# A change to a kernel

A Trainium2 kernel in raw Bass. Each change is traced through the code before it is run; then its result is given, and at the end why.

## The inputs

From the reference program:

~~~python
D_MODEL = 1024
BATCH = 1
SEQ = 1024
DEPTH = 1
CHUNK = 64
Q_BLOCK = 128
D_PLE = 256
D_MIX = D_MODEL
RET_WIDTH = D_MIX // 2
RET_HEADS = 4
RET_HEAD_DIM = RET_WIDTH // RET_HEADS
MLA_HEADS = 4
MLA_NOPE_DIM = 128
MLA_ROPE_DIM = 64
MLA_V_DIM = (D_MIX - RET_WIDTH) // MLA_HEADS
MLA_QK_DIM = MLA_NOPE_DIM + MLA_ROPE_DIM
Q_LORA = 256
KV_LORA = 128
D_FF = -(-8 * D_MODEL // (3 * 256)) * 256
ROPE_BASE = 10000.0
RMS_EPS = 1e-6
GN_EPS = 1e-5
IN_SIZES = (RET_WIDTH, RET_WIDTH, RET_WIDTH, RET_WIDTH, Q_LORA, KV_LORA, MLA_ROPE_DIM)
IN_COLS = sum(IN_SIZES)
IN_SPLITS = tuple(int(v) for v in np.cumsum(IN_SIZES)[:-1])
kernel_name = "hybrid_retention_mla_block"
_drawn_inputs = setup_inputs
def setup_inputs(seed: int = 0) -> dict:
    key = jax.random.key(seed)
    ks = jax.random.split(key, 20)
    f32 = jnp.float32
    def w(k, shape, fan_in):
        return jax.random.normal(k, shape, f32) * (fan_in ** -0.5)
    def gain(k, shape):
        return 1.0 + 0.02 * jax.random.normal(k, shape, f32)
    start = jax.random.randint(ks[2], (BATCH, 1), 0, 4096, dtype=jnp.int32)
    positions = (start + jnp.arange(SEQ, dtype=jnp.int32)[None, :]).astype(jnp.int32)
    return {
        "x": jax.random.normal(ks[0], (BATCH, SEQ, D_MODEL), f32),
        "p": jax.random.normal(ks[1], (DEPTH, BATCH, SEQ, D_PLE), f32),
        "positions": positions,
        "mix_norm_g": gain(ks[3], (DEPTH, D_MODEL)),
        "w_in": w(ks[4], (DEPTH, D_MODEL, IN_COLS), D_MODEL),
        "q_norm_g": gain(ks[5], (DEPTH, Q_LORA)),
        "w_uq": w(ks[6], (DEPTH, Q_LORA, MLA_HEADS * MLA_QK_DIM), Q_LORA),
        "kv_norm_g": gain(ks[7], (DEPTH, KV_LORA)),
        "w_ukv": w(ks[8], (DEPTH, KV_LORA, MLA_HEADS * (MLA_NOPE_DIM + MLA_V_DIM)), KV_LORA),
        "w_o": w(ks[9], (DEPTH, D_MIX, D_MODEL), D_MIX),
        "ffn_norm_g": gain(ks[10], (DEPTH, D_MODEL)),
        "w_ffn_gate": w(ks[11], (DEPTH, D_MODEL, D_FF), D_MODEL),
        "w_ffn_up": w(ks[12], (DEPTH, D_MODEL, D_FF), D_MODEL),
        "w_ffn_down": w(ks[13], (DEPTH, D_FF, D_MODEL), D_FF),
        "ple_norm_g": gain(ks[14], (DEPTH, D_MODEL)),
        "w_ple_gate": w(ks[15], (DEPTH, D_MODEL, D_MODEL), D_MODEL),
        "w_ple_proj": w(ks[16], (DEPTH, D_PLE, D_MODEL), D_PLE),
        "final_norm_g": gain(ks[17], (D_MODEL,)),
    }
def setup_inputs(seed=0):
    import zlib
    import numpy as np
    out = dict(_drawn_inputs(seed))
    spreads = {}
    factors = {'mix_norm_g': 3.549,
     'q_norm_g': 8.0,
     'kv_norm_g': 8.0,
     'ffn_norm_g': 4.538,
     'ple_norm_g': 8.0,
     'final_norm_g': 2.872}
    for name, (base, spread) in spreads.items():
        noise = np.random.default_rng([zlib.crc32(name.encode()), seed]).standard_normal(out[name].shape)
        drawn = base * np.exp(spread * noise) if base else spread * noise
        out[name] = __import__('jax').numpy.asarray(drawn.astype(out[name].dtype))
    for name, factor in factors.items():
        out[name] = (out[name] * factor).astype(out[name].dtype)
    return out
~~~

## The kernel

This version passes the check below. Parts that the changes do not touch are left out, as marked.

~~~python
from contextlib import ExitStack
import numpy as np
import concourse.bass as bass
from concourse import mybir
F32 = mybir.dt.float32
F32R = mybir.dt.float32r
I32 = mybir.dt.int32
ALU = mybir.AluOpType
ACT = mybir.ActivationFunctionType
AXX = mybir.AxisListType.X
P = 128
S = 1024
# ... lines 13 to 56 left out
def build(nc, t_in, out):
    ctx = ExitStack()
    with ctx:
# ... lines 60 to 80 left out
        PS = ctx.enter_context(nc.psum_tensor("PS", [P, 8, HALF], F32))
# ... lines 82 to 91 left out
        def bank(b, n=HALF):
# ... lines 93 to 118 left out
        def raw(m):
            return RAW[:, (m % 4) * 1024:(m % 4) * 1024 + 1024]
# ... lines 121 to 130 left out
        def granule_hi(e, g, c, m):
            a = g * 8192 + c * 1024
            split_hi(e, m, WF[:, a:a + 1024], raw(m))
        def granule_lo(e, g, c, m):
            a = g * 8192 + c * 1024
            split_lo(e, m, WF[:, a + 4096:a + 5120], WF[:, a:a + 1024], raw(m))
# ... lines 137 to 195 left out
        def sp_1(e):
# ... lines 197 to 201 left out
            for m in range(4):
                e.dma_start(raw(m)[:, 0:2 * MLA_IN].rearrange("p (k n) -> p k n", k=2),
# ... lines 204 to 237 left out
        def act_1(e):
# ... lines 239 to 244 left out
            for c in range(4):
                arrived(e, c)
                mixed_hi(GK, 0, c, raw(c), MLA_IN)
# ... lines 248 to 250 left out
            for t in range(T):
# ... lines 252 to 256 left out
                if t >= 4:
                    arrived(e, M_RET + t - 4)
                    e.wait_ge(s_rawb[t - 4], 16)
                    mixed_hi(GK, 1, t - 4, raw(t))
# ... lines 261 to 302 left out
        def dve_1(e):
            def weights_lo(g, c, n=HALF):
                m = g * M_RET + c
                e.wait_ge(w_hi, m + 1)
                mixed_lo(GK, g, c, raw(m), n)
# ... lines 308 to 382 left out
        def sp_out_weights(e, half, m0):
            w = t_in["w_o"].rearrange("(k p) n -> p k n", p=P)
            for c in range(4):
                e.wait_ge(w_lo, m0 + c - 3)
                for k in range(2):
                    e.dma_start(raw(m0 + c)[:, k * HALF:(k + 1) * HALF],
# ... lines 389 to 908 left out
        r_t, r_alo = sem("r_t"), sem("r_alo")
        s_d = [sem(f"s_d{i}") for i in range(4)]
        d_hi, d_lo, f_down, f_added = sem("d_hi"), sem("d_lo"), sem("f_down"), sem("f_added")
# ... lines 912 to 915 left out
        def t_raw(name, p):
            if name == "T1":
                return tmp(p * HALF, HALF)
            return RAW[:, p * HALF:(p + 1) * HALF] if name == "T4" else {"T2": T_RAW2, "T3": T_RAW3}[name]
# ... lines 920 to 925 left out
        B_HALF = {"B11": (0, 0), "B21": (1, 0), "B12": (0, 1), "B22": (1, 1), "T1": (0, 1)}
# ... lines 927 to 934 left out
        PRODUCTS = {"A11": "B11", "A12": "B21", "S4": "B22", "A22": "T4", "S1": "T1", "S2": "T2", "S3": "T3"}
        ORDER = ("A11", "S1", "S2", "A12", "S3", "S4", "A22")
        def upto(j, name):
            return 7 * j + ORDER.index(name) + 1
# ... lines 939 to 1051 left out
        def act_4(e):
# ... lines 1053 to 1071 left out
            def t_hi(p):
                for n, name in ((2, "T2"), (4, "T3")):
# ... lines 1074 to 1098 left out
            for p in range(4):
                e.wait_ge(f_t, 4 * p + 1)
                e.wait_ge(f_prod, 3)
                nc.scalar.copy(pair_cols("T1", 0, p), as_k(t_raw("T1", p))).then_inc(f_t_hi, 1)
# ... lines 1103 to 1116 left out
        def dve_4(e):
# ... lines 1118 to 1129 left out
            def t_sums(p):
# ... lines 1131 to 1135 left out
                nc.vector.tensor_tensor(t_raw("T1", p), T_RAW3, bank(0), ALU.subtract).then_inc(f_t, 1)
# ... lines 1137 to 1140 left out
                nc.vector.tensor_tensor(t_raw("T2", p), bank(3), t_raw("T1", p), ALU.subtract).then_inc(f_t, 1)
                e.wait_ge(f_t, 4 * p + 2)
                nc.vector.tensor_tensor(t_raw("T4", p), bank(1), t_raw("T2", p), ALU.subtract).then_inc(f_t, 1)
                nc.vector.tensor_tensor(t_raw("T3", p), bank(3), T_RAW3, ALU.subtract).then_inc(f_t, 1)
# ... lines 1145 to 1180 left out
            t_sums(3)
            weight_lo(e, 1, "A22")
            z_hidden(e, 0)
            weight_lo(e, 1, "S1")
            weight_lo(e, 1, "S2")
            for p in range(4):
                late_lo("T1", 8 + p + 1, p)
            z_hidden(e, 1)
            weight_lo(e, 1, "S3")
            weight_lo(e, 1, "S4")
            for p in range(4):
                late_lo("T4", 12 + p + 1, p)
        def pool_4(e):
            def t_rest(p):
                for n, name in enumerate(("T2", "T3")):
                    e.wait_ge(f_t_hi, 2 * p + n + 1)
                    if n == 0:
                        e.wait_ge(f_t, 4 * p + 3)
                    nc.gpsimd.tensor_tensor(pair_cols(name, 1, p), as_k(t_raw(name, p)),
                                            pair_cols(name, 0, p).bitcast(F32), ALU.subtract).then_inc(f_t_lo, 1)
            for i in range(T):
                norm_rstd(e, n_ffn, i, 48)
                if i >= 4 and i % 2 == 0:
                    t_rest(i // 2 - 2)
            t_rest(2)
            e.wait_ge(n_ffn.normed, T)
            e.wait_ge(s_g[1], 32)
            sums(e, 1, (1, 2))
            t_rest(3)
            e.wait_ge(f_t_lo, 8)
            sums(e, 1, (3, 4))
        def sums(e, j, which):
            g0, g1, u0, u1 = (raw_gu(j, c * HALF) for c in range(4))
            s1, s2, s3, s4 = S_RAW
            for n in which:
                if j >= 2:
                    e.wait_ge(f_w_lo, upto(j - 1, f"S{n}"))
                    e.wait_ge(f_s, 4 * (j - 1))
                if n == 1:
                    nc.gpsimd.tensor_tensor(s1, u0, u1, ALU.add).then_inc(f_s, 1)
                if n == 2:
                    e.wait_ge(f_s, 4 * j - 3)
                    nc.gpsimd.tensor_tensor(s2, s1, g0, ALU.subtract).then_inc(f_s, 1)
                if n == 3:
                    nc.gpsimd.tensor_tensor(s3, g0, u0, ALU.subtract).then_inc(f_s, 1)
                if n == 4:
                    e.wait_ge(f_s, 4 * j - 2)
                    nc.gpsimd.tensor_tensor(s4, g1, s2, ALU.subtract).then_inc(f_s, 1)
        def weight_hi(e, j, name):
            if name[0] == "S":
                e.wait_ge(f_s, 4 * (j - 1) + int(name[1]))
            if j == 1:
                e.wait_ge(o_done, 2 * T)
                e.wait_ge(s_g[1], 32)
            else:
                e.wait_ge(f_prod, upto(j - 1, name))
            nc.scalar.copy(part(name, 0), part_raw(j, name)).then_inc(f_w_hi, 1)
        def split_upto(j, name):
            return 7 * j + (SPLIT_1 if j == 1 else ORDER).index(name) + 1
        SPLIT_1 = ("A11", "A12", "A22", "S1", "S2", "S3", "S4")
        def weight_lo(e, j, name):
            e.wait_ge(f_w_hi, split_upto(j, name))
            nc.vector.tensor_tensor(part(name, 1), part_raw(j, name), part(name, 0).bitcast(F32),
                                    ALU.subtract).then_inc(f_w_lo, 1)
        def sp_5(e):
            e.wait_ge(f_t14_lo, 8)
            sp_gate_up(e, 2)
            for j in range(1, NB):
                e.wait_ge(f_w_lo, 7 * (j + 1))
                e.wait_ge(f_s, 4 * j)
                if j + 2 < NB:
                    sp_gate_up(e, j + 2)
                elif j == NB - 2:
                    sp_moving(e, 0, (0, 1))
                else:
                    sp_moving(e, 0, (2, 3))
                    sp_rows(e, 0)
                    sp_rows(e, 1)
                    sp_rows(e, 2)
                sp_store(e, j)
# ... lines 1261 to 1275 stand in the diff
            def store(op, src, done):
                e.dma_start(HID[op, i], src).then_inc(done, 16)
            if i == PAIRS - 1:
                e.wait_ge(f_h1, j + 1)
                store(2 if j % 2 else 3, h1, s_rows)
                if j % 2:
                    sp_rows(e, 3)
                e.wait_ge(f_h0, j + 1)
                store(1 if j % 2 else 0, h0, s_rows)
                if j % 2:
                    sp_rows(e, 4)
                return
            if j % 2 == 0:
                return
            e.wait_ge(f_h0, j)
            e.wait_ge(f_h1, j)
            store(0, hidden(j - 1)[0], s_rows)
            e.wait_ge(f_h1, j + 1)
            store(2, h1, s_rows)
            e.wait_ge(f_h0, j + 1)
            store(1, h0, s_rows)
            for n, (op, src) in enumerate(((3, HS1), (5, hidden(j - 1)[1]), (4, HS2), (6, HS4))):
                e.wait_ge(f_hs, 4 * i + n + 1)
                store(op, src, s_row_sums)
        def pe_block(e, j):
            def strassen(name, dst, first):
                e.wait_ge(f_w_lo, split_upto(j, name))
                for k in range(4):
                    w_h, w_l = (part(name, y)[:, k * P:k * P + P] for y in range(2))
                    m_h, m_l = (moving(PRODUCTS[name], y)[:, k, :] for y in range(2))
                    nc.tensor.matmul(dst, w_h, m_h, start=(first and k == 0), stop=False, skip_group_check=True)
                    nc.tensor.matmul(dst, w_h, m_l, start=False, stop=False, skip_group_check=True)
                    last = nc.tensor.matmul(dst, w_l, m_h, start=False, stop=(k == 3), skip_group_check=True)
                last.then_inc(f_prod, 1)
            x, y, a = bank(bank_x(j)), bank(bank_e(j)), bank(bank_a(j))
            for name in ORDER:
                if name == "A11":
                    if j == 1:
                        e.wait_ge(f_t, 4 * 4)
                        e.wait_ge(f_b_lo, 2 * T)
                    if j >= 2:
                        e.wait_ge(f_h0, j - 1)
                    if j == 2:
                        e.wait_ge(f_h1, 1)
                    strassen(name, x, True)
                if name == "S1":
                    if j == 1:
                        e.wait_ge(f_t14_lo, 4)
                    if j >= 2:
                        e.wait_ge(f_silu1, j - 1)
                    strassen(name, y, True)
                if name == "S2":
                    if j == 1:
                        e.wait_ge(f_t_lo, 7)
                    e.wait_ge(f_dup, j)
                    strassen(name, x, False)
                if name == "A12":
                    e.wait_ge(f_dup, j)
                    strassen(name, a, False)
                if name == "S3":
                    if j == 1:
                        e.wait_ge(f_t_lo, 8)
                    e.wait_ge(f_u4, j)
                    strassen(name, x, False)
                if name == "S4":
                    strassen(name, y, False)
                if name == "A22":
                    if j == 1:
                        e.wait_ge(f_t14_lo, 8)
                    e.wait_ge(f_c22, j)
                    strassen(name, x, False)
        def first_product(e, j):
            e.wait_ge(f_prod, upto(j, "A11"))
            if j == 1:
                e.wait_ge(f_h1, 1)
            if j >= 2:
                e.wait_ge(f_silu0, j - 1)
            nc.scalar.copy(bank(bank_a(j)), bank(bank_x(j))).then_inc(f_dup, 1)
        def act_block(e, j):
            x, y, a = bank(bank_x(j)), bank(bank_e(j)), bank(bank_a(j))
# ... lines 1356 to 1377 left out
            e.wait_ge(f_prod, upto(j, "A12"))
            if pairs:
                e.wait_ge(s_rows, 48 * pairs)
                e.wait_ge(f_hs, 4 * pairs if j % 2 else 4 * pairs - 1)
            nc.scalar.activation(h0, a, ACT.Silu).then_inc(f_silu0, 1)
            if more:
                weight_hi(e, j + 1, "A12")
                weight_hi(e, j + 1, "S3")
            else:
                ring_hi(e, 1)
            e.wait_ge(f_prod, upto(j, "S4"))
            if pairs and j % 2 == 0:
                e.wait_ge(s_row_sums, 64 * pairs)
            nc.scalar.activation(h1, y, ACT.Silu).then_inc(f_silu1, 1)
            if more:
                weight_hi(e, j + 1, "S4")
                weight_hi(e, j + 1, "A22")
        def dve_block(e, j):
            x, y = bank(bank_x(j)), bank(bank_e(j))
            more = j + 1 < NB
            def hidden_0(j):
                e.wait_ge(f_silu0, j + 1)
                e.wait_ge(f_prod, upto(j, "A22"))
                h0, _ = hidden(j)
                nc.vector.tensor_tensor(h0, h0, bank(bank_x(j)), ALU.mult).then_inc(f_h0, 1)
            if more and j > 1:
                weight_lo(e, j + 1, "A11")
                weight_lo(e, j + 1, "S1")
            e.wait_ge(f_p5, j)
            e.wait_ge(f_prod, upto(j, "S2"))
            nc.vector.tensor_tensor(y, SUM5, x, ALU.add).then_inc(f_u4, 1)
            if not more:
                ring_lo(e, 0)
            if j == 1:
                weight_lo(e, j + 1, "A11")
                weight_lo(e, j + 1, "S1")
            if more:
                weight_lo(e, j + 1, "S2")
                weight_lo(e, j + 1, "A12")
            e.wait_ge(f_prod, upto(j, "S3"))
            e.wait_ge(f_u4, j)
            nc.vector.tensor_tensor(SUM5, SUM5, x, ALU.add).then_inc(f_c22, 1)
            if more:
                weight_lo(e, j + 1, "S3")
            else:
                ring_lo(e, 1)
            e.wait_ge(f_silu1, j + 1)
            e.wait_ge(f_c22, j)
            _, h1 = hidden(j)
            nc.vector.tensor_tensor(h1, h1, SUM5, ALU.mult).then_inc(f_h1, 1)
            if more:
                weight_lo(e, j + 1, "S4")
            else:
                ring_lo(e, 2)
            hidden_0(j)
            if more:
                weight_lo(e, j + 1, "A22")
        def row_sums(e, i):
            (e0, e1), (o0, o1) = hidden(2 * i), hidden(2 * i + 1)
            if i == 0:
                e.wait_ge(f_t14_lo, 4)
            else:
                e.wait_ge(s_row_sums, 64 * i)
            e.wait_ge(f_h1, 2 * i + 2)
            nc.gpsimd.tensor_tensor(HS1, e1, o1, ALU.add).then_inc(f_hs, 1)
            e.wait_ge(f_h0, 2 * i + 1)
            e.wait_ge(f_hs, 4 * i + 1)
            nc.gpsimd.tensor_tensor(e1, e0, e1, ALU.subtract).then_inc(f_hs, 1)
            nc.gpsimd.tensor_tensor(HS2, HS1, e0, ALU.subtract).then_inc(f_hs, 1)
            e.wait_ge(f_h0, 2 * i + 2)
            e.wait_ge(f_hs, 4 * i + 3)
            nc.gpsimd.tensor_tensor(HS4, o0, HS2, ALU.subtract).then_inc(f_hs, 1)
        def pool_5(e):
            for j in range(2, NB):
                e.wait_ge(s_g[j % 2], 32 * (j // 2 + 1))
                sums(e, j, (1, 2, 3, 4))
                if j % 2 == 0:
                    row_sums(e, j // 2 - 1)
            moving_sum(e, 0, 0)
            for u in range(STEPS):
# ... lines 1458 to 1468 stand in the diff
        RAW_BASE = 16 * 7
        DOWN = (("B11", 0, 0), ("B21", 1, 1), ("T1", 3, 1), ("T2", 4, 0), ("B22", 6, 1), ("T3", 5, 0), ("T4", 2, 0))
        TARGET = ((0, 0), (0, 0), (1, 1), (0, 1), (0, 1), (1, 1), (1, 0))
        DOWN_BANK = ((2, 3, 4, 5), (6, 7, 0, 1))
        def same_banks(s):
            return s - (1, 4, 1, 3, 2, 2, 1)[s % 7]
        PLACE = ((0, 0), (0, 1), 8192, (1, 0), 12288, (1, 1))
        FREED = ("A11", "S1", "S2", "A12", "S3", "S4")
        LATE = {30: 0, 31: 1, 32: 3, 33: 5, 34: 0}
        PLACE_OF = [LATE.get(u, u % 6) for u in range(STEPS)]
        def used_by(u):
            return max((v for v in range(u) if PLACE_OF[v] == PLACE_OF[u]), default=None)
        def ring(u, which, y):
            place = PLACE[PLACE_OF[u]]
            if type(place) is tuple:
                r, late = place
                k = 4 * r + 2 * which
                return (HTL if y else HTH)[:, k:k + 2, late * HALF:late * HALF + HALF]
            a = place + 2048 * which + 1024 * y
            return WF[:, a:a + 1024].rearrange("p (k n) -> p k n", k=2)
        def as_2(x):
            return x.rearrange("p (k n) -> p k n", k=2)
        ROWS_RAW = (JUNK, tmp(2048, 1024), tmp(1024, 1024), tmp(3072, 1024))
        T_BUF = tmp(0, 1024)
        def rows_raw(u):
            return GB[:, :] if u == 0 else ROWS_RAW[(u - 1) % 4]
        def rows_arrived(u):
            n = (u + 3) % 4
            return s_d[n], 16 * ((u + 3) // 4 + (1 if n == 3 and u else 0)) if u else 16
        def moving_raw(u):
# ... lines 1499 to 1505 stand in the diff
                e.wait_ge(s_row_sums, 64 * (PAIRS - 1))
            if u == 2:
                e.wait_ge(s_rows, 48 * (PAIRS - 1) + 32)
            if u == 3:
                e.wait_ge(f_h1, NB)
            if u == 4:
                e.wait_ge(s_rows, 48 * (PAIRS - 1) + 64)
                e.wait_ge(r_alo, 1)
            if u >= 5:
                e.wait_ge(r_alo, u - 3)
            c, op = u // 7, DOWN[u % 7][1]
            done, _ = rows_arrived(u)
            e.dma_start(as_2(rows_raw(u)), HID[op, 2 * c:2 * c + 2].rearrange("a p n -> p a n")).then_inc(done, 16)
        def sp_moving(e, c, which):
# ... lines 1520 to 1527 stand in the diff
                    e.wait_ge(d_lo, 7 * c - 1)
                if c and g == 3:
                    e.wait_ge(r_t, 4 * c - 1)
                    e.wait_ge(d_lo, 7 * c - 2)
                if c < CHUNKS:
                    odd, late = g % 2, g // 2
                    rows = w[c * 4 * P:(c + 1) * 4 * P].rearrange("(a b p) n -> b p a n", a=2, b=2)
                    e.dma_start(as_2(raw(g)), rows[odd, :, :, late * HALF:(late + 1) * HALF]).then_inc(s_raw[g], 16)
                elif g < 2:
                    e.wait_ge(s_rows, 48 * (PAIRS - 1) + 64)
                    ops = HID[1:3, PAIRS - 1] if g else HID[0:4:3, PAIRS - 1]
                    e.dma_start(as_2(raw(g)), ops.rearrange("o p n -> p o n")).then_inc(s_raw[g], 16)
                else:
                    r = NB - 2 + g - 2
                    e.dma_start(raw(g), w[r * P:(r + 1) * P, :]).then_inc(s_raw[g], 16)
        def moving_arrived(e, c, g):
# ... lines 1544 to 1560 stand in the diff
            if n == 3:
                moving_arrived(e, c, 1)
                e.wait_ge(d_lo, 7 * c + 4)
                e.wait_ge(r_t, 4 * c + 2)
                nc.gpsimd.tensor_tensor(T_BUF, raw(1), T_BUF, ALU.subtract).then_inc(r_t, 1)
        def ring_hi(e, u):
            c, q = u // 7, u % 7
            before = used_by(u)
            if before is None:
                e.wait_ge(f_prod, upto(NB - 1, FREED[u]))
            else:
                e.wait_ge(f_down, 4 * before + 4)
            name = DOWN[q][0]
            if name[0] == "T":
                e.wait_ge(r_t, 4 * c + int(name[1]))
            else:
                moving_arrived(e, c, {"B11": 0, "B21": 1, "B22": 3}[name])
            nc.scalar.copy(ring(u, 1, 0), as_2(moving_raw(u))).then_inc(d_hi, 1)
            done, count = rows_arrived(u)
            e.wait_ge(done, count)
            nc.scalar.copy(ring(u, 0, 0), as_2(rows_raw(u))).then_inc(d_hi, 1)
        def ring_lo(e, u):
            e.wait_ge(d_hi, 2 * u + 1)
            nc.vector.tensor_tensor(ring(u, 1, 1), as_2(moving_raw(u)), ring(u, 1, 0).bitcast(F32),
                                    ALU.subtract).then_inc(d_lo, 1)
        def rows_lo(e, u):
            e.wait_ge(d_hi, 2 * u + 2)
            nc.gpsimd.tensor_tensor(ring(u, 0, 1), as_2(rows_raw(u)), ring(u, 0, 0).bitcast(F32),
                                    ALU.subtract).then_inc(r_alo, 1)
        def pe_step(e, s):
            q = s % 7
            e.wait_ge(d_lo, s + 1)
            e.wait_ge(r_alo, s + 1)
            before = same_banks(s)
            for p in range(4):
                if before >= 0:
                    e.wait_ge(f_added, 4 * before + p + 1)
                elif q == 0 and p == 2:
                    e.wait_ge(f_h0, NB - 1)
                    e.wait_ge(f_silu1, NB - 1)
                elif q == 1 and p == 0:
                    e.wait_ge(f_silu0, NB)
                    e.wait_ge(f_silu1, NB)
                    e.wait_ge(f_h0, NB)
                dst = bank(DOWN_BANK[DOWN[q][2]][p])
                for k in range(2):
                    h_h, h_l = (ring(s, 0, y)[:, k, p * P:p * P + P] for y in range(2))
                    w_h, w_l = (ring(s, 1, y)[:, k, :] for y in range(2))
                    nc.tensor.matmul(dst, h_h, w_h, start=(q < 3 and k == 0), stop=False, skip_group_check=True)
                    nc.tensor.matmul(dst, h_h, w_l, start=False, stop=False, skip_group_check=True)
                    last = nc.tensor.matmul(dst, h_l, w_h, start=False, stop=(k == 1), skip_group_check=True)
                last.then_inc(f_down, 1)
        def add_step(e, s, p):
            q = s % 7
            late, half = TARGET[q]
            e.wait_ge(f_down, 4 * s + p + 1)
            if s >= 2:
                e.wait_ge(f_added, 4 * (s - 1) + p + 1)
# ... lines 1619 to 1624 stand in the diff
        def down_hi(e, n):
            moving_arrived(e, CHUNKS, n)
# ... lines 1627 to 1633 stand in the diff
            e.wait_ge(d_lo, STEPS + 4)
            for t in range(T):
                for half in range(2):
                    n = 2 * t + half
                    if n < 4:
                        e.wait_ge(f_added, N_DOWN - 2 + n if n < 2 else N_DOWN)
                    else:
                        e.wait_ge(f_added, N_DOWN + n - 3)
                    dst = bank(4 + n % 4)
                    for jj in range(GROUP):
                        h_h, h_l = (down_part(jj, y, t * P, P) for y in range(2))
                        w_h, w_l = (down_part(2 + jj, y, half * HALF, HALF) for y in range(2))
                        nc.tensor.matmul(dst, h_h, w_h, start=(jj == 0), stop=False)
                        nc.tensor.matmul(dst, h_h, w_l, start=False, stop=False)
                        last = nc.tensor.matmul(dst, h_l, w_h, start=False, stop=(jj == GROUP - 1))
                    last.then_inc(f_down, 1)
                more(t)
        def pe_5(e):
            for j in range(1, NB):
                pe_block(e, j)
            for s in range(STEPS):
                pe_step(e, s)
            def turn(t):
                if t in (4, 6):
                    ple_turn(e, t // 2 - 2)
            pe_down(e, turn)
            ple_turn(e, 2)
        def act_5(e):
            for j in range(1, NB):
                act_block(e, j)
            for u in range(2, STEPS):
# ... lines 1665 to 1671 stand in the diff
            e.wait_ge(f_added, N_DOWN)
            add_x(e, bank(4 + n % 4), n // 2, (n % 2) * HALF, HALF, f_added)
        def dve_5(e):
            for j in range(1, NB):
                dve_block(e, j)
            e.wait_ge(n_ffn.normed, T)
            e.wait_ge(o_added, 2 * T)
            for s in range(STEPS):
                add_step(e, s, 0)
# ... lines 1681 to 1692 stand in the diff
        g_last = sem("g_last")
        g_gate, g_done, g_sig, g_mul, g_added = sem("g_gate"), sem("g_done"), sem("g_sig"), sem("g_mul"), sem("g_added")
        s_out = [sem(f"s_out{i}") for i in range(4)]
        PW = 16384
        PIN = tmp(0, 2048).rearrange("p (t n) -> p t n", t=T)
        PTP = [WF[:, c:c + 2048].rearrange("p (k n) -> p k n", k=2) for c in (8192, 10240)]
        GATE_AT = ((0, 4096), (12288, 0))
        SIG = [JUNK[:, 0:HALF], JUNK[:, HALF:2 * HALF]]
        def piece_at(z):
            if z < 2:
                return PW + 2048 * z, 1024
            half, c = (z - 2) // 4, (z - 2) % 4
            return GATE_AT[half][c // 2] + 1024 * (c % 2), 2048
        def piece_raw(z):
            return GB[:, :] if z < 6 else raw(z)
        def piece_hi(e, z):
            a, _ = piece_at(z)
            e.wait_ge(s_e[z % 4], 16 * (z // 4 + 1))
            if z == 0:
                e.wait_ge(f_prod, 7 * NB)
            if z < 2:
                nc.scalar.copy(WF[:, a:a + 1024], piece_raw(z)).then_inc(e_hi, 1)
                return
            for i in range(2):
                last = gained_hi(WF[:, a + i * HALF:a + i * HALF + HALF], piece_raw(z)[:, i * HALF:i * HALF + HALF],
                                 piece_gain(z, i))
            last.then_inc(e_hi, 1)
        def piece_gain(z, i):
            k = 2 * K + 2 * ((z - 2) % 4) + i
            return GK[:, k:k + 1]
        def piece_lo(e, z):
            a, n = piece_at(z)
            e.wait_ge(e_hi, z + 1)
            if z < 2:
                nc.gpsimd.tensor_tensor(WF[:, a + n:a + n + 1024], piece_raw(z), WF[:, a:a + 1024].bitcast(F32),
                                        ALU.subtract).then_inc(e_lo, 1)
                return
            if z == 2:
                e.wait_ge(e_lo, 2)
            for i in range(2):
                b = a + i * HALF
                last = gained_lo(WF[:, b + n:b + n + HALF], piece_raw(z)[:, i * HALF:i * HALF + HALF], WF[:, b:b + HALF],
                                 piece_gain(z, i))
            last.then_inc(e_lo, 1)
        def sp_piece(e, z):
            if z < 2:
                e.wait_ge(e_lo if z else r_alo, 1)
                e.dma_start(piece_raw(z), t_in["w_ple_proj"][z * P:(z + 1) * P, :]).then_inc(s_e[z % 4], 16)
                return
            if z < 6:
                e.wait_ge(e_lo, z)
            else:
                e.wait_ge(d_lo, STEPS + 4)
            half, c = (z - 2) // 4, (z - 2) % 4
            w = t_in["w_ple_gate"].rearrange("(k p) n -> p k n", p=P)
            e.dma_start(piece_raw(z).rearrange("p (k n) -> p k n", k=2),
                        w[:, 2 * c:2 * c + 2, half * HALF:(half + 1) * HALF]).then_inc(s_e[z % 4], 16)
        def sp_6(e):
            e.wait_ge(r_alo, STEPS)
            e.wait_ge(d_lo, STEPS)
            e.dma_start(PIN, t_in["p"].rearrange("(t p) n -> p t n", p=P)).then_inc(s_p, 16)
            for z in range(6, 10):
                sp_piece(e, z)
            e.wait_ge(e_lo, 6)
            e.dma_start(GB[:, :], t_in["final_norm_g"].partition_broadcast(P)).then_inc(s_gain, 16)
            for t in range(T - 1):
                e.wait_ge(n_out.normed, t + 1)
                e.dma_start(out[t * P:(t + 1) * P, :], raw(t)).then_inc(s_out[t % 4], 16)
            e.wait_ge(n_out.normed, T)
            e.dma_start(out[(T - 1) * P:T * P, 0:HALF], raw(T - 1)[:, 0:HALF]).then_inc(s_out[3], 16)
            for c in range(4):
                e.wait_ge(s_out[c], 16 * T // 4 + (16 if c == 3 else 0))
        def ple_squares(e, t):
            e.wait_ge(f_added, N_DOWN + 2 * t + 2)
            if t == 0:
                e.wait_ge(r_alo, STEPS)
            if t:
                e.wait_ge(n_ple.squares, t)
            norm_squares(e, n_ple, t, 48, X3[:, t, :], tmp(2048, 1024))
        def ple_turn(e, t):
            e.wait_ge(f_added, N_DOWN + 2 * t + 2)
# ... lines 1774 to 1778 left out
        def act_6(e):
            def p_high(t):
                e.wait_ge(p_turned, t + 1)
                if t == 0:
                    e.wait_ge(f_down, N_DOWN + 2 * T)
# ... lines 1784 to 1822 left out
            nc.scalar.activation(raw(T - 1)[:, HALF:D], raw(T - 1)[:, HALF:D], ACT.Copy,
                                 scale=rstd_of(96, T - 1)).then_inc(g_last, 1)
            e.wait_ge(g_last, 3)
            e.dma_start(out[(T - 1) * P:T * P, HALF:D], raw(T - 1)[:, HALF:D]).then_inc(s_out[3], 16)
# ... lines 1827 to 1834 left out
        def dve_6(e):
# ... lines 1836 to 1873 left out
            nc.vector.tensor_scalar(raw(T - 1)[:, 0:HALF], raw(T - 1)[:, 0:HALF], rstd_of(96, T - 1), None,
                                    ALU.mult).then_inc(n_out.normed, 1)
        def last_half(e, half):
# ... lines 1877 to 1880 left out
            nc.vector.tensor_tensor(raw(T - 1)[:, cols], X3[:, T - 1, cols], GB[:, cols], ALU.mult).then_inc(g_last, 1)
        def out_rows(e, t):
# ... lines 1883 to 1888 left out
            norm_rows(e, n_out, t, 96, X3[:, t, :], raw(t))
# ... lines 1890 to 1901 left out
        def pe_6(e):
            e.wait_ge(s_p, 16)
            for u in range(2 * T):
# ... lines 1905 to 1907 left out
                if u < 2:
                    e.wait_ge(f_added, N_DOWN + 2 * T - 2 + 2 * u)
# ... lines 1910 to 2012 left out
~~~

## The check

Each version is built for the chip and then run in the instruction-level simulator with its race detector on. The run must end, and the outputs must be finite and agree with the reference within bounds. A version can fail by a data race, a semaphore race, a deadlock, NaN or inf, wrong values, a read of memory that it has not written, or a refusal by the build. The simulator fills memory that was never written with NaN and refuses most reads of bytes that still belong to an earlier tile.

## Change 1, to the kernel above

~~~diff
--- before.py
+++ after.py
@@ -1261,15 +1261,15 @@
             for u in range(5, STEPS):
                 sp_rows(e, u)
                 c, q = u // 7, u % 7
+                if u >= 14 and u % 4 == 2:
+                    sp_piece(e, (u - 14) // 4)
                 if q == 6:
                     sp_moving(e, c + 1, (0,))
-                if c and q == 2:
-                    sp_moving(e, c, (1, 3))
-                if c and q == 3:
+                if c and q == 0:
+                    sp_moving(e, c, (3, 1))
+                if c and q == 1:
                     sp_moving(e, c, (2,))
-                if u >= 12 and u % 4 == 0:
-                    sp_piece(e, u // 4 - 3)
-            sp_moving(e, CHUNKS, (1, 3, 2))
+            sp_moving(e, CHUNKS, (3, 1, 2))
         def sp_store(e, j):
             h0, h1 = hidden(j)
             i = j // 2
@@ -1458,11 +1458,12 @@
                 c, q = u // 7, u % 7
                 if c and q == 1:
                     moving_sum(e, c, 0)
-                if q in (3, 4, 5):
-                    moving_sum(e, c, q - 2)
+                if q in MOVING_SUM_AT:
+                    moving_sum(e, c, MOVING_SUM_AT[q])
                 rows_lo(e, u)
                 if u in (14, 18):
                     piece_lo(e, (u - 14) // 4)
+        MOVING_SUM_AT = {2: 1, 4: 2, 5: 3}
         CHUNKS = 5
         STEPS = 7 * CHUNKS
         N_DOWN = 4 * STEPS
@@ -1499,7 +1500,7 @@
             name = DOWN[u % 7][0]
             if name in ("B11", "B21", "B22"):
                 return raw({"B11": 0, "B21": 1, "B22": 3}[name])
-            return raw(2) if name == "T3" else T_BUF
+            return {"T1": raw(0), "T3": raw(2)}.get(name, T_BUF)
         def sp_rows(e, u):
             if u == 0:
                 e.wait_ge(s_rows, 48 * (PAIRS - 1))
@@ -1520,8 +1521,8 @@
             w = t_in["w_ffn_down"]
             for g in which:
                 if c and g == 0:
-                    e.wait_ge(r_t, 4 * c - 3)
-                    e.wait_ge(d_lo, 7 * c - 6)
+                    e.wait_ge(r_t, 4 * c - 2)
+                    e.wait_ge(d_lo, 7 * c - 4)
                 if c and g == 1:
                     e.wait_ge(r_t, 4 * c)
                 if c and g == 2:
@@ -1544,17 +1545,18 @@
             e.wait_ge(s_raw[g], RAW_BASE + 16 * (c + 1))
         def moving_sum(e, c, n):
             if n == 0:
+                moving_arrived(e, c, 0)
+                moving_arrived(e, c, 2)
+                e.wait_ge(d_lo, 7 * c + 1)
+                nc.gpsimd.tensor_tensor(raw(0), raw(2), raw(0), ALU.subtract).then_inc(r_t, 1)
+            if n == 1:
                 if c == 0:
                     e.wait_ge(s_row_sums, 64 * (PAIRS - 1))
                 else:
                     e.wait_ge(d_lo, 7 * c)
-                moving_arrived(e, c, 0)
-                moving_arrived(e, c, 2)
-                nc.gpsimd.tensor_tensor(T_BUF, raw(2), raw(0), ALU.subtract).then_inc(r_t, 1)
-            if n == 1:
                 moving_arrived(e, c, 3)
-                e.wait_ge(d_lo, 7 * c + 3)
-                nc.gpsimd.tensor_tensor(T_BUF, raw(3), T_BUF, ALU.subtract).then_inc(r_t, 1)
+                e.wait_ge(r_t, 4 * c + 1)
+                nc.gpsimd.tensor_tensor(T_BUF, raw(3), raw(0), ALU.subtract).then_inc(r_t, 1)
             if n == 2:
                 e.wait_ge(r_t, 4 * c + 1)
                 nc.gpsimd.tensor_tensor(raw(2), raw(3), raw(2), ALU.subtract).then_inc(r_t, 1)
@@ -1619,6 +1621,7 @@
             elif s == 1:
                 e.wait_ge(f_added, p + 1)
             add_x(e, bank(DOWN_BANK[DOWN[q][2]][p]), p + 4 * late, half * HALF, HALF, f_added)
+        LAST_ORDER = (0, 3, 1, 2)
         def down_part(n, y, a=0, width=1024):
             c = 8192 + 2048 * n + 1024 * y + a
             return WF[:, c:c + width]
@@ -1627,7 +1630,7 @@
             e.wait_ge(f_down, 4 * (26 if n < 2 else 28) + 4)
             nc.scalar.copy(down_part(n, 0), raw(n)).then_inc(d_hi, 1)
         def down_lo(e, n):
-            e.wait_ge(d_hi, 2 * STEPS + n + 1)
+            e.wait_ge(d_hi, 2 * STEPS + LAST_ORDER.index(n) + 1)
             nc.vector.tensor_tensor(down_part(n, 1), raw(n), down_part(n, 0).bitcast(F32),
                                     ALU.subtract).then_inc(d_lo, 1)
         def pe_down(e, more):
@@ -1665,7 +1668,7 @@
                 ring_hi(e, u)
                 if u >= 14 and u % 4 == 2:
                     piece_hi(e, (u - 14) // 4)
-            for n in range(4):
+            for n in LAST_ORDER:
                 down_hi(e, n)
         def add_down(e, n):
             e.wait_ge(f_down, N_DOWN + n + 1)
@@ -1681,12 +1684,14 @@
                 add_step(e, s, 1)
                 if s + 3 < STEPS:
                     ring_lo(e, s + 3)
+                else:
+                    down_lo(e, LAST_ORDER[s + 3 - STEPS])
                 add_step(e, s, 2)
                 add_step(e, s, 3)
                 if s >= 18 and s % 4 == 2 and s <= 30:
                     piece_lo(e, (s - 10) // 4)
-                if s >= 31:
-                    down_lo(e, s - 31)
+                if s == STEPS - 2:
+                    down_lo(e, LAST_ORDER[3])
         s_p, p_turned, p_hi, p_lo = sem("s_p"), sem("p_turned"), sem("p_hi"), sem("p_lo")
         s_e = [sem(f"s_e{i}") for i in range(4)]
         e_hi, e_lo, g_kh = sem("e_hi"), sem("e_lo"), sem("g_kh")
~~~

### Trace

1. Hunks, in diff order.
- SP loop: `sp_piece` moves to u = 14, 18, ..., 34. Loads of raw(3), raw(1) move to q == 0 and raw(2) to q == 1. The final order is (3, 1, 2).
- Pool loop: sums 1, 2, 3 now run at q = 2, 4, 5, through `MOVING_SUM_AT`.
- `moving_raw`: T1 now lives in raw(0).
- `sp_moving` g == 0: waits become `r_t` 4c-2 and `d_lo` 7c-4.
- `moving_sum`: T1 is formed in place in raw(0), and T2 goes into `T_BUF`. Waits move with them.
- `LAST_ORDER` = (0, 3, 1, 2): new `down_lo` index and new `down_hi` order.
- DVE tail: new places for `down_lo`.

2. Constants. D_FF = 2816 is 22 row blocks, so NB = 22, PAIRS = 11, CHUNKS = 5 and STEPS = 35. `ring_lo(u)` brings `d_lo` to u+1. Pool brings `r_t` to 4c+1..4c+4 for T1..T4. Step order is B11, B21, T1, T2, B22, T3, T4.

3. Is T1 written over B11 too early? The write is `tensor_tensor(raw(0), raw(2), raw(0), ...)`. It waits for `d_lo` 7c+1, which is `ring_lo(7c)`, and that waited for `d_hi` 14c+1, the ScalarE copy of B11. Both readers are finished. Arrivals of raw(0) and raw(2) are waited on. Output and second input are the same bytes, element for element, all in SBUF on Pool, so the operands are legal.

4. T2 = raw(3) - raw(0). `e.wait_ge(r_t, 4 * c + 1)` makes T1 visible, so the value is B22 - T1 as before. `T_BUF` previously held T4 of chunk c-1, whose split is `ring_lo(7c-1)`, so `d_lo` 7c frees it. For c = 0 the `s_row_sums` wait moved here with the first `T_BUF` write. The removed `d_lo` 7c+3 protected T1 in `T_BUF`, and T1 is no longer there.

5. T3 overwrites raw(2). T1's read of it is covered by `r_t` 4c+1, and raw(3) was awaited at n == 1 earlier on the same queue. T4 overwrites T2 after `d_lo` 7c+4, which is `ring_lo(7c+3)`, the T2 split, and after `r_t` 4c+2. `ring_hi` waits `4 * c + int(name[1])`, which still names the right sum.

6. Reload of raw(0) for chunk c. Its last readers are the T2 sum (`r_t` 4(c-1)+2 = 4c-2) and the T1 split (u = 7c-5, `d_lo` 7c-4). Both new numbers match exactly. raw(1): `r_t` 4c covers T4, and T4 itself waited for `d_lo` 7c-3, past the B21 split. raw(2): `d_lo` 7c-1 is the T3 split. raw(3): `r_t` 4c-1 and `d_lo` 7c-2 cover T3 and B22.

7. Could a second increment of `s_raw[g]` meet an older wait? Each reload is gated by a consumer placed after that arrival wait: raw(0)'s waits precede `r_t` 4c+1 and `d_lo` 7c+1, and its next load needs `r_t` 4c+2. The other three are gated the same way by the counts in step 6. One load per semaphore is in flight.

8. Start-up: does Pool block ahead of its loop? `moving_sum(e, 0, 0)` now waits for `d_lo` 1. `ring_lo(0)` stands in the last `dve_block`, after `f_u4`. The Pool work it leans on, `sums(21)` and the row sums, is already issued. raw(2) is loaded by `sp_moving(e, 0, (2, 3))` before the last store. ScalarE's `ring_hi(2)` then gets `r_t` 1, DVE's `ring_lo(2)` follows, and `f_h0` 22 follows that. SP's rows 0 to 2 are queued before the final store, so no cycle appears. The copy of `f_p5`'s producer is left out but not altered.

9. Middle trip, c = 3. SP u = 20 loads raw(0) after `r_t` 10, `d_lo` 17. SP u = 21 loads raw(3) after `r_t` 11, `d_lo` 19, then raw(1) after `r_t` 12. That T4 sum is at Pool u = 19 and needs `d_lo` 18, given at DVE s = 14. SP u = 22 issues rows (`r_alo` 19), piece 2 (`e_lo` 2), then raw(2) (`d_lo` 20). Pool u = 22 needs `d_lo` 22, from `ring_lo(21)` at DVE s = 18, before that trip's `piece_lo(2)`. No circle.

10. Do the later pieces stall DVE? `piece_lo(2)` at s = 18 needs `piece_hi(2)` at ScalarE u = 22, thus SP u = 22. That needs `e_lo` 2 from Pool u = 18, raw(1) of chunk 3 and `f_down` 68, all available. `piece_lo(3)` at s = 22 needs ScalarE u = 26. T1 and T2 of chunk 3 come at Pool u = 22, 23 and T3 at u = 25, none needing DVE past s = 22. `piece_lo(4)` at s = 26 needs ScalarE u = 30, where T1 of chunk 4 needs `d_lo` 29, given at s = 25.

11. `piece_lo(5)` at s = 30 needs ScalarE u = 34 and SP u = 34. These need `e_lo` 5 (s = 26), `r_alo` 31, `r_t` 20 (Pool u = 33, `d_lo` 32, given at s = 28) and `f_down` 124. DVE passed `add_step(30, 3)`, so that last count is reached. The range reaches u = 34, hence z = 5 is not lost. Piece 0 still waits `r_alo` 1 for GB, and later ones wait on `e_lo` z.

12. DVE tail: s = 32 runs `down_lo(0)`, s = 33 runs `down_lo(3)` and then, at its end, `down_lo(2)`, and s = 34 runs `down_lo(1)`. So 2 is taken before 1, unlike ScalarE's order. Is that a hang? `down_lo(2)` waits for `d_hi` 74, all four copies. Those need raw(1) (`r_t` 20), raw(2) (`d_lo` 34) and `f_down` 116. All are reached before DVE s = 34. `down_lo(1)` waits for 73, already met. Indices are each used once, and `d_lo` ends at 39, as `pe_down` expects.

13. Down buffers: n = 0, 1 use WF 8192 to 12288, last read at step 26. n = 2, 3 use 12288 to 16384, last read at step 28. `LATE` keeps steps 30 to 34 out of both. The `f_down` wait depends on n, so the permuted order keeps the right one. `sp_6` waits `d_lo` 35, still exactly `ring_lo(34)`, as that precedes every `down_lo`.

14. Names: `MOVING_SUM_AT` and `LAST_ORDER` are build-level names like `STEPS`, which `pool_5` also reads before its definition line.

15. Weighing: no fault was found. The riskiest new access is T1 in raw(0). It is closed by `d_lo` 7c+1 before the write and by `r_t` 4c-2 with `d_lo` 7c-4 before the reload. The out-of-order `down_lo(2)` only waits longer. The forecast is a pass, with small doubt from the omitted lines.

Verdict before the run: it passes the check (chance of passing: 90 in 100).

### Result

The version failed with a data race.

~~~text
PsumBankConflict: PSUM bank conflict (core 0): PE WRITE(PS) and the earlier DVE READ(PS) both use PSUM bank 4, partitions 0-31, and nothing orders them: the earlier instruction is DVE instruction #1112 and engine PE is only synchronized with DVE instructions through #1111.
Prior Instruction I-6072 : DVE TensorTensor wait:S[f_added]>=135 out=[dt.float32@X_set+6144:[[8192, 128], [1, 512]]] in=[dt.float32@X_set+6144:[[8192, 128], [1, 512]], dt.float32@PS_set+2048:[[4096, 128], [1, 512]]] op=AluOpType.add  update:S[f_added]++1
Current Instruction I-11735 :  PE Matmult wait:S[f_added]>=138 out=[dt.float32@PS_set+2048:[[4096, 128], [1, 512]]] in=[dt.float32r@WF_set+12288:[[20480, 128], [1, 512]], dt.float32r@WF_set+8192:[[20480, 128], [1, 128]]] start_tensor_calc=True stop_tensor_calc=False tile_size=(128, 128) tile_position=(0, 0) 
~~~

## Trying a fix

The matmul is the first of `pe_down`, n = 0: it writes bank 4 after `f_added` 138. The earlier read waits for `f_added` 135 = 4 * 33 + 3, so it is `add_step(34, 2)`. T4 uses `DOWN_BANK[0]`, so p = 2 reads bank 4 and brings 139; p = 3 reads bank 5 and brings 140. Counts 138 and 139 for n = 0, 1 are each one short. Before the change the last `down_lo` stood after `add_step(34, 3)`, so `d_lo` 39 covered both reads. The new `down_lo(e, LAST_ORDER[s + 3 - STEPS])` gives 39 before p = 2. The repair must wait for each bank's own add, for n = 1 too. Banks 6 and 7 were last added at step 32. Correcting the counts keeps the new `down_lo` placement.

~~~diff
--- before.py
+++ after.py
@@ -1640,5 +1640,5 @@
                     n = 2 * t + half
                     if n < 4:
-                        e.wait_ge(f_added, N_DOWN - 2 + n if n < 2 else N_DOWN)
+                        e.wait_ge(f_added, N_DOWN - 1 + n if n < 2 else N_DOWN)
                     else:
                         e.wait_ge(f_added, N_DOWN + n - 3)
~~~

The waits become 139 for bank 4 and 140 for bank 5, exactly the increments of `add_step(34, 2)` and `add_step(34, 3)`. Those adds need only `f_down` counts from step 34, which TensorE issued earlier, so no circle arises. From n = 4 on, the count N_DOWN + n - 3 already names the add that frees each bank. The remaining risk is another reader that leaned on `d_lo` 39 in left-out lines; a pass is likely. Chance of passing: 91 in 100.

The patched version passed the check.

The pass confirms that counts 139 and 140 order banks 4 and 5 in the simulator; the patched version was not run on a chip. It cures the fault: each wait names that bank's own add, and nothing of the change is given up. The last `down_lo` could instead stand after the adds. "Those adds need only `f_down` counts" is false: `add_step(34, 2)` also waits for `f_added` 135.

## Why change 1 failed

The deciding rule is in the message and in the Trainium skill's PSUM page: a TensorE write and a VectorE read of one bank and quadrant at once raise `PSUM_COLLISION`, and the hardware does not arbitrate. The matmul with `start` could also overwrite the sum before it is added. A chip is exposed to both (not run). Before the change only `e.wait_ge(d_lo, STEPS + 4)` ordered these accesses.

The trace in hindsight. Step 12 went wrong. It noted that `down_lo(1)` now runs at s = 34 and closed with "`d_lo` ends at 39, as `pe_down` expects". It checked that the count is reached, but not which earlier DVE instructions that count used to imply. It did not compare the `f_added` waits in `pe_down` with the last reads of banks 4 and 5.

The removed `if s >= 31: down_lo(e, s - 31)` stood after all four adds, so its ordering was visible in the diff, and the short counts stood in the printed `N_DOWN - 2 + n if n < 2`.

Step 13 checked the buffers of the down products but not their PSUM banks. Step 15 therefore wrongly found no fault and named the wrong riskiest access. The counts recomputed in steps 5, 6, 9, 10 and 11 hold.

To carry over. When an instruction that increments a semaphore moves ahead of others on its engine, list which accesses each wait that its increment satisfies used to cover, and check that the remaining waits still order them, buffer by buffer and in PSUM bank by bank.
